# A change to a kernel

A Trainium2 kernel in raw Bass. Each change is traced through the code before it is run; then its result is given, and at the end why.

## The inputs

From the reference program:

~~~python
D_MODEL = 1024
BATCH = 1
SEQ = 128
DEPTH = 2
DEC_BATCH = 1
DEC_SEQ = 256
PAST_LEN = 128
GRID_W = 64
N_MIXERS = 2
N_A_LAYERS = (DEPTH + 1) // 2
N_B_LAYERS = DEPTH // 2
A_HEAD_DIM = 64
A_HEADS = D_MODEL // A_HEAD_DIM
A_KV_HEADS = 4
B_HEAD_DIM = 64
B_HEADS = D_MODEL // (2 * B_HEAD_DIM)
N_EXPERTS = 16
N_GROUPS = 4
EXPERTS_PER_GROUP = N_EXPERTS // N_GROUPS
TOP_K = 2
D_EXPERT = 512
N_MOD = 6
ROPE_THETA = 10000.0
Q_BLOCK = 128
EPS = 1e-6
kernel_name = 'hybrid_diffusion_gqa_diffattn_grouped_moe_step'
_drawn_inputs = setup_inputs
def setup_inputs(seed: int = 0) -> dict:
    key = jax.random.key(seed)
    ks = jax.random.split(key, 32)
    f32 = jnp.float32
    nrm = lambda k, shape, s: jax.random.normal(k, shape, f32) * s
    D = D_MODEL
    return {
        'x_prompt': nrm(ks[0], (BATCH, SEQ, D), 1.0),
        'x_sample': nrm(ks[1], (DEC_BATCH, DEC_SEQ, D), 1.0),
        'cache_k_a': nrm(ks[2], (DEC_BATCH, N_A_LAYERS, PAST_LEN, A_KV_HEADS, A_HEAD_DIM), 1.0),
        'cache_v_a': nrm(ks[3], (DEC_BATCH, N_A_LAYERS, PAST_LEN, A_KV_HEADS, A_HEAD_DIM), 1.0),
        'cache_k_b': nrm(ks[4], (DEC_BATCH, N_B_LAYERS, PAST_LEN, B_HEADS, 2, B_HEAD_DIM), 1.0),
        'cache_v_b': nrm(ks[5], (DEC_BATCH, N_B_LAYERS, PAST_LEN, B_HEADS, 2 * B_HEAD_DIM), 1.0),
        'c': nrm(ks[6], (DEC_BATCH, D), 1.0),
        'c_ctx': nrm(ks[7], (D,), 1.0),
        'w_mod': nrm(ks[8], (DEPTH, D, N_MOD * D), 0.5 * D ** -0.5),
        'b_mod': nrm(ks[9], (DEPTH, N_MOD * D), 0.02),
        'g_attn': 1.0 + nrm(ks[10], (DEPTH, D), 0.02),
        'g_ffn': 1.0 + nrm(ks[11], (DEPTH, D), 0.02),
        'w_qkv_a': nrm(ks[12], (N_A_LAYERS, D, (A_HEADS + 2 * A_KV_HEADS) * A_HEAD_DIM), D ** -0.5),
        'w_o_a': nrm(ks[13], (N_A_LAYERS, A_HEADS * A_HEAD_DIM, D), (A_HEADS * A_HEAD_DIM) ** -0.5),
        'g_q_a': 1.0 + nrm(ks[14], (N_A_LAYERS, A_HEAD_DIM), 0.02),
        'g_k_a': 1.0 + nrm(ks[15], (N_A_LAYERS, A_HEAD_DIM), 0.02),
        'w_qkv_b': nrm(ks[16], (N_B_LAYERS, D, 3 * D), D ** -0.5),
        'w_o_b': nrm(ks[17], (N_B_LAYERS, D, D), D ** -0.5),
        'lam_q1': nrm(ks[18], (N_B_LAYERS, B_HEAD_DIM), 0.1),
        'lam_k1': nrm(ks[19], (N_B_LAYERS, B_HEAD_DIM), 0.1),
        'lam_q2': nrm(ks[20], (N_B_LAYERS, B_HEAD_DIM), 0.1),
        'lam_k2': nrm(ks[21], (N_B_LAYERS, B_HEAD_DIM), 0.1),
        'g_sub_b': 1.0 + nrm(ks[22], (N_B_LAYERS, 2 * B_HEAD_DIM), 0.02),
        'w_router': nrm(ks[23], (D, N_EXPERTS), D ** -0.5),
        'b_router': nrm(ks[24], (N_EXPERTS,), 0.01),
        'w_gate': nrm(ks[25], (DEPTH, N_EXPERTS, D, D_EXPERT), D ** -0.5),
        'w_up': nrm(ks[26], (DEPTH, N_EXPERTS, D, D_EXPERT), D ** -0.5),
        'w_down': nrm(ks[27], (DEPTH, N_EXPERTS, D_EXPERT, D), D_EXPERT ** -0.5),
        'g_final': 1.0 + nrm(ks[28], (D,), 0.02),
    }
def setup_inputs(seed=0):
    import zlib
    import numpy as np
    out = dict(_drawn_inputs(seed))
    spreads = {}
    factors = {'g_attn': 2.943,
     'g_q_a': 8.0,
     'g_k_a': 3.014,
     'lam_q2': 2.893,
     'lam_k2': 2.685,
     'g_sub_b': 25.651,
     'g_final': 7.495,
     'cache_k_a': 8.0,
     'cache_v_a': 8.0,
     'cache_k_b': 8.0,
     'cache_v_b': 8.0}
    for name, (base, spread) in spreads.items():
        noise = np.random.default_rng([zlib.crc32(name.encode()), seed]).standard_normal(out[name].shape)
        drawn = base * np.exp(spread * noise) if base else spread * noise
        out[name] = __import__('jax').numpy.asarray(drawn.astype(out[name].dtype))
    for name, factor in factors.items():
        out[name] = (out[name] * factor).astype(out[name].dtype)
    return out
~~~

## The kernel

This version passes the check below. Parts that the changes do not touch are left out, as marked.

~~~python
from contextlib import ExitStack
import numpy as np
import concourse.bass as bass
from concourse import mybir
F32 = mybir.dt.float32
I32 = mybir.dt.int32
ALU = mybir.AluOpType
ACT = mybir.ActivationFunctionType
X = mybir.AxisListType.X
P = 128
D = 1024
NT = 3
KC = D // P
E = 16
NG = 4
GRID_W = 64
CAP = 64
XT = (2 * NT * P - 1) // CAP
# ... lines 19 to 22 left out
DEEP = 3
N_MOD = 6
# ... lines 25 to 27 left out
C_TOK = C_IOTA + CAP
# ... lines 29 to 50 left out
def params(i):
# ... lines 52 to 55 left out
    c[:, C_B:C_QK] = cols(i["b_mod"].reshape(2, N_MOD, D)[:, 0:2])
# ... lines 57 to 61 left out
    c[:, C_B2:C_BEFORE] = cols(i["b_mod"].reshape(2, N_MOD, D)[:, 3:5])
    return c
def shape_constants():
    c = np.zeros((P, C_N), np.float32)
    c[:, C_ID:C_ID + P] = np.eye(P)
    c[:, C_UP:C_UP + P] = np.triu(np.ones((P, P)))
    c[:, C_ONE:C_ONE + P] = 1.0
    inv = np.power(np.float32(10000.0), -np.arange(0, 32, 2, dtype=np.float32) / np.float32(32))
    for t in range(2):
        tok = np.arange(P) + P * t
        row = (tok // GRID_W).astype(np.float32)[:, None] * inv
        col = (tok % GRID_W).astype(np.float32)[:, None] * inv
        c[:, C_COS + 64 * t:C_COS + 64 * (t + 1)] = np.concatenate([np.cos(row)] * 2 + [np.cos(col)] * 2, 1)
        c[:, C_SIN + 64 * t:C_SIN + 64 * (t + 1)] = np.concatenate(
            [-np.sin(row), np.sin(row), -np.sin(col), np.sin(col)], 1)
    c[:, C_REVE:C_REVE + E] = E - np.arange(E)
    c[:, C_REVG:C_REVG + NG] = NG - np.arange(NG)
    c[:, C_THR:C_THR + 5] = CAP * np.arange(1, 6)
    c[:, C_IOTA:C_IOTA + CAP] = np.arange(1, CAP + 1)
    c[:, C_BEFORE:C_BEFORE + 16] = np.tril(np.ones((4, 4)), -1).reshape(-1)
    c[:, C_KEY:C_KEY + E] = np.where(np.arange(E) < DEEP, 1e5 - 1e4 * np.arange(E), E - 1 - np.arange(E))
    c[:, C_RANK:C_RANK + E] = RANK_AT
    c[:, C_TOK:C_TOK + NT] = np.arange(P)[:, None] + P * np.arange(NT)
    return c
def hybrid_step_kernel(nc, t_):
    with ExitStack() as ctx:
        def sb(name, shape, dt=F32):
            return ctx.enter_context(nc.sbuf_tensor(name, shape, dt))
        sems = {}
        def S(name):
            if name not in sems:
                sems[name] = ctx.enter_context(nc.semaphore(name))
            return sems[name]
        FIRST = dict(mod_ps=12, cols_turned=4, mod_sb=12, mod_stored=32, ld_gate_attn=32, ld_cache=32, xn_ready=3,
                     xn_turned=6, mod_bias=32, hT_dve=3, hT_act=3, qkv_done=9, qkv_copied=9, qk_ready=3, qk_turned=10, qkT_dve=5,
                     qkT_act=5, state_out=32, s_done=24, nm_ready=24, p_ready=24, p_turned=24, pT_act=24, pT_dve=24,
# ... lines 98 to 104 stand in the diff
        FIRST |= {f"{x}_main": E for x in ("gu", "silu", "h", "h_turned", "hT", "down")}
        FIRST |= dict(one_hot_main=E // 2, x_picked_main=E // 2 - 1, xT_main=E // 2 - 1, gu_half=E, down_half=E,
                      pick_one=2, row_one=2, turned_one=2, xT_one=2)
        def tile_sem(name, l):
            return S(f"{name}{l}") if name.endswith("_more") else S(name)
        def at(name, l, n):
            if name.endswith("_more"):
                return tile_sem(name, l), n
            return S(name), n + (FIRST[name] if l == 1 else 0)
        mod_d = nc.dram_tensor("mod_scratch", [2, 2, N_MOD * D], F32, kind="Internal").ap()
        h_d = nc.dram_tensor("h_scratch", [NT * P, D], F32, kind="Internal").ap()
        y_d = nc.dram_tensor("y_scratch", [TILES * CAP, D], F32, kind="Internal").ap()
# ... lines 117 to 122 stand in the diff
        cvec = sb("cvec", [P, 2, KC])
        colp = sb("colp", [P, 2, 2, KC])
        a1 = sb("a1", [P, 2, KC])
        rope_qk = sb("rope_qk", [P, 2, 2, 2, 64])
        small = sb("small", [P, 16])
        ss = sb("ss", [P, 64])
        rs = sb("rs", [P, 64])
        nm = sb("nm", [P, 2, 2])
        sm = sb("sm", [P, 4, 2])
        rsm = sb("rsm", [P, 4, 2])
        work = sb("work", [P, 19520])
        rti = sb("rti", [P, 6], I32)
        nxi = sb("nxi", [P, E], I32)
        idxi = sb("idxi", [P, E // 2], I32)
        eidi = sb("eidi", [P, E], I32)
        rkm = sb("rkm", [P, E * NT])
        rkq = sb("rkq", [P, E * NT])
        rkx = sb("rkx", [P, NT])
        PS = ctx.enter_context(nc.psum_tensor("PS", [P, 8, 512], F32))
        gcol = cf[:, C_G:C_B].rearrange("p (l k) -> p l k", l=2)
        bcol = cf[:, C_B:C_QK].rearrange("p (l m k) -> p l m k", l=2, m=2)
        gqk = cf[:, C_QK:C_SUB].rearrange("p (w d) -> p w d", w=2)
        gsub = cf[:, C_SUB:C_LAM]
        wr = cf[:, C_WR:C_BR].rearrange("p (k e) -> p k e", k=KC)
        br = cf[:, C_BR:C_G2]
        gcol2 = cf[:, C_G2:C_B2].rearrange("p (l k) -> p l k", l=2)
        bcol2 = cf[:, C_B2:C_BEFORE].rearrange("p (l m k) -> p l m k", l=2, m=2)
        w2 = modsb[:, 4:6, :].rearrange("p v (k e) -> p v k e", k=KC)
        shifted = modsb[:, 6:8, :].rearrange("p v (k e) -> p v k e", k=KC)
        colp2 = modsb[:, 8, 0:32].rearrange("p (v m k) -> p v m k", v=2, m=2)
        a2 = modsb[:, 8, 32:48].rearrange("p (v k) -> p v k", v=2)
        cbc = modsb[:, 8, 48:80].rearrange("p (v e) -> p v e", v=2)
# ... lines 155 to 162 left out
        qT = r1.rearrange("p (k n) -> p k n", k=KC)
        xn = r2.rearrange("p (t n) -> p t n", t=NT)
        q = xn
        k_ = r3.rearrange("p (t n) -> p t n", t=NT)
        oT = r3.rearrange("p (k n) -> p k n", k=KC)
        v = work[:, W_V:W_V + 4096].rearrange("p (t n) -> p t n", t=4)
        kc = gate_bc[:, 0, :]
        kT = work[:, W_KT:W_KT + 4096].rearrange("p (k n) -> p k n", k=KC)
        pr_ = work[:, W_P:W_P + 1536].rearrange("p (i m n) -> p i m n", i=2, m=2)
        gate_flat = gate_bc[:].rearrange("p a b -> p (a b)")
        ptt = gate_flat[:, 0:1536].rearrange("p (i m n) -> p i m n", i=2, m=2)
        zero = gate_flat[:, 1536:2048]
        lamv = gate_bc[:, 1, 0:256].rearrange("p (a b) -> p a b", a=4)
        sqo = work[:, W_SQ:W_SQ + 2 * P].rearrange("p (a b) -> p a b", a=2)
        sqb = work[:, W_KT:W_KT + 4096]
        tmp1 = work[:, W_P:W_P + 1024]
        tmp2 = work[:, W_P + 1024:W_P + 2048]
        hperm = r1.rearrange("p (t n) -> p t n", t=NT)
        gbc = work[:, W_V:W_V + 1024]
        junk = [work[:, W_R2 + 1024 * t:W_R2 + 1024 * (t + 1)] for t in range(NT)]
        hTr = work[:, W_V + 1024:W_V + 3072].rearrange("p (i b n) -> p i b n", i=2, b=2)
        sbc = work[:, W_KT:W_KT + 4096].rearrange("p (v m n) -> p v m n", v=2, m=2)
        W_E, W_S = 3072, 3072 + 3 * SLOT
        xTp = gate_flat[:, 0:1024].rearrange("p (k n) -> p k n", k=KC)
        sg = gate_flat[:, 1024:1536].rearrange("p (b n) -> p b n", b=2)
        hE = gate_flat[:, 1536:2048].rearrange("p (b n) -> p b n", b=2)
        xTx = work[:, W_S:W_S + 512].rearrange("p (k n) -> p k n", k=KC)
        hTt = work[:, W_S + 512:W_S + 1024].rearrange("p (b c n) -> p b c n", b=2, c=2)
        ys = work[:, W_S + 1024:W_S + 2560].rearrange("p (b n) -> p b n", b=3)
        hotp = work[:, W_S + 2560:W_S + 2944].rearrange("p (t n) -> p t n", t=NT)
        hot1 = modsb[:, 4:7, :]
# ... lines 194 to 200 stand in the diff
        ygate = [[ys[:, 0, :], ys[:, 1, :]], [ys[:, 2, :], modsb[:].rearrange("p a b -> p (a b)")[:, 0:512]]]
        gfin = ring[:, 3, 0:D]
        xrow = modsb[:].rearrange("p a b -> p (a b)")[:, 0:D]
        xro = modsb[:].rearrange("p a b -> p (a b)")[:, D:D + 512]
        rt = work[:, W_S + 3136:W_S + 4096]
# ... lines 206 to 212 stand in the diff
            def add(kind, l, j, s=None):
                nonlocal n
                jobs.append((kind, l, j, n % NSLOT if s is None else s))
                n += 1
            for j in (0, 2):
                add("mod", 0, j, j)
            add("qkv", 0, 0, 4)
            for j in (1, 3):
                add("mod", 0, j, j)
            n = 5
            for j in (1, 2):
                add("qkv", 0, j)
            for j in range(4, 12):
                add("mod", 0, j)
            for j in range(2):
                add("mod", 1, j)
            for kind, l, j, s in (("wo", 0, 0, 2), ("wo", 0, 1, 5), ("mod", 1, 2, 3), ("mod", 1, 3, 4)):
                add(kind, l, j, s)
            return jobs, n
        jobs, _ = plan()
        uses = [0] * (3 * DEEP)
        place = {}
        for kind, l, j, s in jobs:
            place[(kind, l, j)] = (s, uses[s])
            uses[s] += 1
        moe_base = [list(uses)]
        for s in range(3 * DEEP):
            uses[s] += len(range(s // 3, E, DEEP))
        jobs_b = ([("qkv", 1, j) for j in range(6)] + [("mod", 1, j) for j in range(4, 10)] +
                  [("wo", 1, j) for j in range(2)] + [("mod", 1, j) for j in (10, 11)])
        for (kind, l, j), s in zip(jobs_b, (3, 0, 1, 2, 4, 5, 3, 0, 1, 2, 4, 5, 3, 4, 0, 1)):
# ... lines 244 to 252 left out
        wqkv = [t_["w_qkv_a"][0], t_["w_qkv_b"][0]]
        wo = [t_["w_o_a"][0], t_["w_o_b"][0]]
        block = ctx.enter_context(nc.Block())
        @block.sync
        def _(sp):
            freed = [None] * NSLOT
            def load(kind, l, j):
# ... lines 260 to 263 left out
                src = {"mod": t_["w_mod"][l], "qkv": wqkv[l], "wo": wo[l]}[kind]
                if (kind, l, j) == ("qkv", 0, 0):
                    sp.dma_start(ring[:, s, 0:2048], src[j][:, 0:2048]).then_inc(w_ready[s], 16)
                    return
                sp.dma_start(ring[:, s, :], src[j]).then_inc(w_ready[s], 16)
            def part(l, i, m, half, before, e=None):
                w = (t_["w_gate"], t_["w_up"], t_["w_down"])[m]
# ... lines 271 to 276 left out
            def experts(l):
# ... lines 278 to 292 left out
                for s in range(NSLOT):
                    last = max(range(s // 3, E, DEEP))
                    freed[s] = at("gu_main" if s % 3 < 2 else "down_main", l, last + 1)
            sp.dma_start(cvec[:].rearrange("p v k -> p (v k)"), t_["cond"]).then_inc(S("ld_c"), 16)
            sp.dma_start(x[:, 0, :], t_["x_prompt"][0]).then_inc(S("ld_x"), 16)
            sp.dma_start(x[:, 1:3, :], t_["x_sample"][0].rearrange("(t p) n -> p t n", p=P)).then_inc(S("ld_x"), 16)
            for lo, hi in ((C_ID, C_UP), (C_G, C_QK)):
                sp.dma_start(cf[:, lo:hi], t_["params"][:, lo:hi]).then_inc(S("ld_par"), 16)
            for kind, l, j, _s in jobs:
                load(kind, l, j)
                if (kind, l, j) == ("qkv", 0, 0):
                    for lo, hi in ((C_UP, C_G), (C_QK, C_N)):
                        sp.dma_start(cf[:, lo:hi], t_["params"][:, lo:hi]).then_inc(S("ld_rest"), 16)
                if (kind, l, j) == ("mod", 0, 3):
                    s = place[("qkv", 0, 0)][0]
                    sp.dma_start(ring[:, s, 2048:4096], wqkv[0][0][:, 2048:4096]).then_inc(w_second[s], 16)
                    sp.dma_start(lamv.rearrange("p a b -> p (a b)"), t_["lam"]).then_inc(S("ld_lam"), 16)
            experts(0)
            for kind, l, j in jobs_b:
                if (kind, j) == ("qkv", 1):
                    sp.wait_ge(*at("ld_y2", 0, 32))
                if (kind, j) == ("qkv", 4):
                    sp.wait_ge(*at("x_moe", 0, 1))
# ... lines 316 to 319 left out
        def _(pool):
            def bc(ap1d):
                return ap1d.partition_broadcast(P)
            pool.memset(cs[:], 0.0).then_inc(S("cs_zero"), 1)
            pool.memset(zero, 0.0).then_inc(S("cs_zero"), 1)
            for l in range(2):
                pool.dma_start(mod_d[l], t_["b_mod"][l].partition_broadcast(2)).then_inc(S("mod_bias"), 32)
            def mod_store(l):
                pool.wait_ge(S("mod_bias"), 64)
                pool.wait_ge(*at("mod_sb", l, 12))
                for vec in range(2):
                    pool.dma_start(mod_d[l, vec].rearrange("(n g c) -> g n c", g=4, c=P)[:, 4:12, :],
                                   modsb[vec:P:32, 4:12, :], accum_op=ALU.add).then_inc(S("mod_stored"), 16)
            def row_bc(dst, l, vec, m, sem):
                pool.dma_start(dst, bc(mod_d[l, vec, m * D:(m + 1) * D])).then_inc(S(sem), 16)
            def cache(l):
                kk, vv = (t_["cache_k_a"], t_["cache_v_a"]) if l == 0 else (t_["cache_k_b"], t_["cache_v_b"])
                n = 256 if l == 0 else 1024
                fk = "p a b -> p (a b)" if l == 0 else "p a b c -> p (a b c)"
                pool.dma_start(kc[:, 0:n], kk[0, 0].rearrange(fk)).then_inc(S("ld_cache"), 16)
                pool.dma_start(v[:, 3, 0:n], vv[0, 0].rearrange("p a b -> p (a b)")).then_inc(S("ld_cache"), 16)
            def states(l):
                n = 256 if l == 0 else 1024
                pool.wait_ge(*at("qkv_copied", l, 9 if l == 0 else 18))
                pool.dma_start(t_[f"state_v{l}"], v[:, 0, 0:n]).then_inc(S("state_out"), 16)
                if l == 0:
                    pool.wait_ge(*at("qk_ready", 0, 1))
                pool.dma_start(t_[f"state_k{l}"], k_[:, 0, 0:n]).then_inc(S("state_out"), 16)
            def ffn_rows(l):
                pool.wait_ge(*at("o_done", l, 24))
                for vec in range(2):
                    row_bc(gate_bc[:, vec, :], l, vec, 2, "ld_gate_attn")
                pool.dma_start(gbc, bc(t_["g_ffn"][l])).then_inc(S("ld_rows"), 16)
                for vec in range(2):
                    row_bc(sbc[:, vec, 0, :], l, vec, 3, "ld_rows")
                    row_bc(sbc[:, vec, 1, :], l, vec, 4, "ld_rows")
            def store_h(l):
                for t in range(NT):
                    pool.wait_ge(*at("h_ready", l, t + 1))
                    pool.dma_start(h_d[P * t:P * (t + 1), :], hperm[:, t, :]).then_inc(S("h_stored"), 16)
            def gather_x(l, pair):
                pool.wait_ge(*at("idx_ready", l, pair))
                if pair > 1:
                    pool.wait_ge(*at("x_picked_main", l, pair - 1))
                elif l == 0:
                    pool.wait_ge(S("cols_turned"), 5)
                pool.indirect_dma_start(xrow, None, h_d,
                                        bass.IndirectOffsetOnAxis(ap=idxi[:, pair:pair + 1], axis=0)
                                        ).then_inc(S("x_rows"), 16)
            def moe_dmas(l):
# ... lines 370 to 387 stand in the diff
                pool.wait_ge(*at("more_stored", l, 1))
                for t in range(NT):
                    for k in range(2):
# ... lines 391 to 396 stand in the diff
            states(0)
            pool.wait_ge(S("cs_zero"), 2)
            pool.dma_start(y_d[(E - 2) * CAP:].rearrange("r n -> (r n)").rearrange("(p c n) -> p c n", p=P, n=512),
                           zero.unsqueeze(1).to_broadcast([P, XT + 2, 512])).then_inc(S("y_cleared"), 16)
            pool.wait_ge(*at("mod_stored", 0, 32))
            pool.wait_ge(S("y_cleared"), 16)
            ffn_rows(0)
            store_h(0)
            moe_dmas(0)
            pool.wait_ge(*at("x_moe", 0, 1))
            pool.wait_ge(*at("joined", 0, NT - 1))
            cache(1)
            states(1)
            mod_store(1)
            pool.wait_ge(*at("mod_stored", 1, 32))
            ffn_rows(1)
            store_h(1)
            moe_dmas(1)
            for n, t in enumerate((1, 0, 2)):
                pool.wait_ge(S("y_ready"), n + 1)
                dst = t_["y_prompt"] if t == 0 else t_["y_sample"][P * (t - 1):P * t, :]
                pool.dma_start(dst, yk[0][:, t, :]).then_inc(S("y_out"), 16)
            pool.wait_ge(S("y_out"), 16 * NT)
        steps = [(t, pr) for t in range(NT) for pr in range(8)]
        MOD_BEFORE = [(0, 4), (0, 5), (0, 6)]
        MOD_WITHIN = ({i: slot for i, slot in zip(range(0, 26, 3), [(0, j) for j in range(7, 12)] + [(1, j) for j in range(4)])},
                      {i: (1, j) for i, j in zip(range(1, 24, 3), range(4, 12))})
        SUB_AT = 19
        SUB_HEADS = {20: (0, 3), 21: (3, 6), 22: (6, 8), 23: (8, 10), 24: (10, 12), 25: (12, 14), 26: (14, 16)}
        def pT_bank(l, i, m):
            return 4 + m if l == 0 else 4 + i % 2
        def blocks_of(t):
            return [0] if t == 0 else [1, 2, 3]
        def kcols(t):
            return slice(0, P) if t == 0 else slice(P, 4 * P)
# ... lines 432 to 443 left out
        def _(pe):
# ... lines 445 to 448 left out
            def mod_slot(l, j):
# ... lines 450 to 454 left out
                for k in range(KC):
                    for g in range(4):
                        mm = pe.matmul(PS[32 * g:32 * g + 32, 7, 0:P], cs[:, k, :],
                                       ring[:, s, 512 * k + P * g:512 * k + P * (g + 1)], start=(k == 0), stop=(k == KC - 1))
# ... lines 459 to 473 left out
            def first_projection():
                s = slot_ready("qkv", 0, 0)
                for half in range(2):
                    if half:
                        pe.wait_ge(w_second[s], 16)
                    for t in range(NT):
                        pe.wait_ge(*at("hT_act" if half else "hT_dve", 0, t + 1))
                        for k in range(4 * half, 4 * half + 4):
                            if t == 2 and k == 2:
                                turn_cols(0, 6, (1, 3))
                            mm = pe.matmul(PS[:, 2 * t, :], hT[:, k, P * t:P * (t + 1)], ring[:, s, 512 * k:512 * (k + 1)],
# ... lines 485 to 493 left out
            def add_rows(l, t):
                pe.wait_ge(*at("r_ready", l, t))
                for g in range(2):
                    mm = pe.matmul(PS[:, JOIN[t] + g, :], ident, yk[0][:, t, 512 * g:512 * (g + 1)], start=False,
# ... lines 498 to 500 left out
            def project(l, kind, nslots, lhs, ready, within=None, first=0):
                for j in range(first, nslots):
                    s = slot_ready(kind, l, j)
                    for t in range(NT):
# ... lines 505 to 509 left out
                        for k in range(KC):
                            if within:
                                within(j, t, k)
                            mm = pe.matmul(PS[:, 2 * t, :], lhs[:, k, P * t:P * (t + 1)], ring[:, s, 512 * k:512 * (k + 1)],
# ... lines 514 to 525 left out
            def next_transposes(j, t, k):
                if j == 0 and k == KC - 2 and t < 2:
                    if t == 1:
                        pe.wait_ge(S("x_kept"), 1)
                    norm_transposes(1, t + 1)
            def qk_transposes(l):
                pe.wait_ge(*at("ld_cache", l, 32))
                if l == 1:
                    pe.wait_ge(S("x_kept"), 2)
# ... lines 535 to 661 left out
            def ranks(l):
                pe.wait_ge(*at("oh_ready", l, 1))
                pe.matmul(PS[:, 2, 0:48], upper, R(0, 48), start=True, stop=False)
                pe.matmul(PS[:, 2, 16:48], ones, R(0, 32), start=False, stop=False)
                pe.matmul(PS[:, 2, 32:48], ones, R(0, 16), start=False, stop=True).then_inc(S("ranks"), 1)
                for t in range(NT):
                    mm = pe.matmul(PS[:, 3, 0:16], ones, R(16 * t, 16), start=(t == 0), stop=(t == NT - 1))
                mm.then_inc(S("ranks"), 1)
            def experts(l):
# ... lines 671 to 674 left out
                def pick_one(e):
# ... lines 676 to 678 left out
                    for t in range(NT):
                        for g in range(2):
                            mm = pe.matmul(PS[CAP * g:CAP * (g + 1), 0, :], hotp[:, t, CAP * e:CAP * (e + 1)],
# ... lines 682 to 690 left out
                def index_pair(pair):
                    pe.wait_ge(*at("one_hot_main", l, pair + 1))
                    if pair > 1:
                        pe.wait_ge(*at("xT_main", l, pair - 1))
                    hot = hot1 if pair == 1 else hotp
# ... lines 696 to 699 left out
                def turn_pair(pair):
                    pe.wait_ge(*at("idx_ready", l, pair))
                    pe.wait_ge(*at("x_rows", l, 16 * pair))
# ... lines 703 to 705 left out
                def pick_further(e, nth):
                    pe.wait_ge(*at("one_hot_more", l, nth + e))
                    for t in range(NT):
                        for g in range(2):
                            mm = pe.matmul(PS[CAP * g:CAP * (g + 1), 4, :], hotx[:, t, :], hperm[:, t, 512 * g:512 * (g + 1)],
# ... lines 711 to 722 left out
                def gate_up(b, e, nth, between=None):
# ... lines 724 to 728 left out
                    for k in range(KC):
# ... lines 730 to 734 left out
                        for g in range(2):
                            mm = pe.matmul(PS[64 * g:64 * g + 64, 4 * b + 1, :],
                                           xTx[:, k, :] if b else xTp[:, k, CAP * (e % 2):CAP * (e % 2 + 1)],
# ... lines 738 to 742 left out
                def turn_w():
                    pe.wait_ge(*at("hot_scaled", l, 1))
                    for i in range(2):
                        for t in range(NT):
                            for g in range(2):
                                mm = pe.matmul(PS[CAP * g:CAP * (g + 1), 4 + i, P * t:P * (t + 1)],
                                               hotp[:, t, CAP * i:CAP * (i + 1)], ident, start=True, stop=True)
                    mm.then_inc(S("w_turned"), 1)
                def join(i):
                    pe.wait_ge(*at("wT_ready", l, 1))
                    for t in range(NT):
                        vec = min(t, 1)
                        pe.wait_ge(*at("y_gated", l, 3 + vec if i else 2))
                        for g in range(2):
                            mm = pe.matmul(PS[:, JOIN[t] + g, :], wT[i][CAP * g:CAP * (g + 1), P * t:P * (t + 1)],
                                           ygate[vec][i][CAP * g:CAP * (g + 1), :], start=(i == 0 and t == 0),
# ... lines 759 to 856 left out
        def _(dve):
            chain = [0]
            def link(ins):
                chain[0] += 1
                ins.then_inc(S("dve_chain"), 1)
                dve.wait_ge(S("dve_chain"), chain[0])
# ... lines 863 to 867 left out
            def rstd(n, inv_n, o=0):
                roots[0] += 1
                dve.tensor_scalar(rs[:, o:o + n], ss[:, o:o + n], inv_n, EPS, ALU.mult, ALU.add).then_inc(S("var_ready"), 1)
# ... lines 871 to 874 left out
            def norm_attn(l, t):
                dve.wait_ge(*at("sq_attn", l, t + 1))
                rstd(1, 1.0 / D, t)
                src = summed(t) if l and t else x[:, t, :]
                dve.tensor_scalar(xn[:, t, :], src, rs[:, t:t + 1], None, ALU.mult).then_inc(S("xn_ready"), 1)
            def cols(l, bank, js):
# ... lines 881 to 891 left out
                ks = slice(4 * j0, 4 * j1)
# ... lines 893 to 929 left out
            def norm_rope_a(w, src, nh, name):
                dve.wait_ge(S("q_squared" if w == 0 else "k_squared"), NT)
                link(dve.tensor_reduce(ss[:, 0:NT * nh], by_head(sqb[:, 3072 * w:3072 * w + NT * nh * 64], NT * nh), X, ALU.add))
# ... lines 933 to 1002 left out
            def sub_var(o, n):
                dve.wait_ge(S("o_squared"), o + n)
                roots[0] += 1
                dve.tensor_scalar(rs[:, o:o + n], ss[:, o:o + n], 1.0 / P, EPS, ALU.mult, ALU.add).then_inc(S("var_ready"), 1)
# ... lines 1007 to 1039 left out
            def attn_to_ffn(l):
                dve.wait_ge(*at("ld_gate_attn", l, 32))
                if l == 1:
                    dve.wait_ge(S("x_kept"), 2)
# ... lines 1044 to 1085 left out
            def norm_ffn(l, t):
                turned_x(l, t)
                dve.wait_ge(*at("sq_ffn", l, t + 1))
                rstd(1, 1.0 / D, t)
# ... lines 1090 to 1098 left out
            def one_hot(out, ranks):
                return dve.tensor_tensor(out, cf[:, C_IOTA:C_IOTA + CAP].unsqueeze(1).unsqueeze(1).to_broadcast(out.shape),
# ... lines 1101 to 1104 left out
            def route(l):
                dve.wait_ge(*at("logits", l, NT))
                oh = R(0, 48)
                sg_ = R(48, 48)
                p6 = R(144, 72).rearrange("p (g c) -> p g c", g=12)
                t3 = lambda ap, n: ap.rearrange("p (t e) -> p t e", t=n)
                oh1, oh2 = R(216, 48), R(264, 48)
                cnt = R(688 + 114, 16)
                gs, gm, ing, t0 = R(360, 12), R(372, 3), R(375, 12), R(387, 12)
                place4 = t3(R(416, 48), 12)
                cand2 = R(748, 192)
                cmp_ = R(818, 80)
# ... lines 1117 to 1124 left out
                beats, ties = R(556, 192).rearrange("p (g i j) -> p g i j", g=12, i=4), cand2.rearrange("p (g i j) -> p g i j", g=12, i=4)
# ... lines 1126 to 1154 left out
                key, nxe = R(O_KEY, E), R(O_NXE, E)
# ... lines 1156 to 1162 left out
                link(dve.tensor_reduce(R(O_POS, E), ahead, X, ALU.add))
                link(dve.tensor_tensor(takes, R(O_POS, E).unsqueeze(1).to_broadcast(sq),
# ... lines 1165 to 1178 left out
            def places(l):
                sq = [P, E, E]
                pos = R(O_POS, E)
# ... lines 1182 to 1184 left out
                link(dve.tensor_tensor(ahead, ahead, R(O_NXE, E).unsqueeze(1).to_broadcast(sq), ALU.mult))
                link(dve.tensor_reduce(R(O_BASE, E), ahead, X, ALU.add))
            def rows(l):
                oh = R(0, 48)
                t3 = lambda ap, n: ap.rearrange("p (t e) -> p t e", t=n)
                oh1, oh2 = R(216, 48), R(264, 48)
                cand = R(312, 48)
                vv, cc = R(400, 6), R(406, 6)
                sm3, rk = R(412, 3), R(416, 48)
                rr, bs, jj, tl = R(464, 6), R(470, 6), R(476, 6), R(482, 6)
                cmp_ = R(556, 80)
                thr = cf[:, C_THR:C_THR + 5]
                for k, o in enumerate((oh1, oh2)):
                    link(dve.tensor_tensor(cand, o, R(48, 48), ALU.mult))
# ... lines 1199 to 1203 left out
                for k, o in enumerate((oh1, oh2)):
                    link(dve.tensor_tensor(t3(cand, 3), t3(o, 3), rkm[:].rearrange("p (e t) -> p t e", t=NT), ALU.mult))
                    link(dve.tensor_reduce(rr[:, 3 * k:3 * k + 3], t3(cand, 3), X, ALU.add))
                    for row, of in ((bs, O_BASE), (cc, O_POS)):
                        link(dve.tensor_tensor(t3(cand, 3), t3(o, 3), R(of, E).unsqueeze(1).to_broadcast([P, 3, E]), ALU.mult))
                        link(dve.tensor_reduce(row[:, 3 * k:3 * k + 3], t3(cand, 3), X, ALU.add))
                e6, valid = R(O_E6, 6), R(O_VALID, 6)
                for i in range(2):
                    link(dve.scalar_tensor_tensor(e6, cc, float(E - 1 + i), small[:, 8:14], ALU.is_equal, ALU.mult))
                    link(dve.tensor_tensor(wq[:, :, i], e6[:, 0:3], e6[:, 3:6], ALU.add))
# ... lines 1214 to 1224 left out
                link(dve.scalar_tensor_tensor(rr, jj, -float(CAP), rr, ALU.mult, ALU.add))
                link(dve.scalar_tensor_tensor(tl, tl, float(CAP), rr, ALU.mult, ALU.add))
                link(dve.scalar_tensor_tensor(tl, tl, -1.0, valid, ALU.add, ALU.mult))
                dve.tensor_copy(rti[:], tl).then_inc(S("rows_ready"), 1)
            def experts(l):
# ... lines 1230 to 1237 left out
                def take_index(pair):
                    dve.wait_ge(*at("idx_main", l, pair))
                    dve.tensor_copy(idxi[:, pair:pair + 1], PS[:, 6, 0:1]).then_inc(S("idx_ready"), 1)
# ... lines 1241 to 1246 left out
                def scale_hot():
                    h4 = hotp.rearrange("p t (i n) -> p t i n", i=2)
                    dve.tensor_tensor(h4, h4, wq.unsqueeze(3).to_broadcast([P, NT, 2, CAP]), ALU.mult).then_inc(S("hot_scaled"), 1)
# ... lines 1250 to 1265 left out
                def turn_one():
                    dve.wait_ge(*at("turned_one", l, 2))
                    dve.tensor_copy(xTp[:, :, CAP:2 * CAP].rearrange("p (g c) n -> p c g n", g=2),
                                    PS[:, 6, :].rearrange("p (c g n) -> p c g n", c=4, g=2)).then_inc(S("xT_one"), 1)
                def first_further(e):
                    link(dve.tensor_scalar(rkx[:], rkq[:, NT * e:NT * (e + 1)], -float(CAP), None, ALU.add))
# ... lines 1272 to 1277 left out
                def further(e):
                    nx = dve.value_load(nxi[0:1, e:e + 1], min_val=0, max_val=5)
                    with dve.If(nx > 0):
                        with dve.Fori(0, nx):
# ... lines 1282 to 1287 left out
                            dve.tensor_scalar(rkx[:], rkx[:], -float(CAP), None, ALU.add).then_inc(tile_sem("rank_more", l), 1)
# ... lines 1289 to 1293 left out
                        dve.nop()
                def main(e):
                    pair = e // 2 + 1
                    last = pair == E // 2
                    if e % 2 == 0 and e and not last:
                        take_index(pair)
                        if pair == E // 2 - 1:
                            scale_hot()
                    gated(0, e + 1)
                    if e == E - 2:
                        take_w()
                    if e == 0:
                        take_index(1)
                        take_one()
                    if e % 2 == 0 and pair + 1 < E // 2:
                        hot_pair(l, pair + 1, rkq)
                    if e < E - 3:
                        first_further(e + 1)
                    if e % 2 and not last:
                        take_pair(pair)
                    take_hT(0, e + 1, 2 if e < E - 1 else 0)
                    if e == 0:
                        turn_one()
                ranks_in_order(l)
                if l == 0:
                    dve.wait_ge(S("mod_stored"), 32)
                hot_pair(l, 1, rkq)
                dve.wait_ge(*at("nx_ready", l, 1))
                first_further(0)
                places(l)
                expert(0)
                if l == 0:
# ... lines 1326 to 1331 stand in the diff
                        keep_gated(l, 0)
            def keep_gated(l, i):
                dve.wait_ge(*at("down_main", l, E - 1 + i))
# ... lines 1335 to 1351 stand in the diff
                    link(last)
                    link(dve.tensor_tensor(x[:, 0, :], x[:, 0, :], yk[0][:, 0, :], ALU.add))
            def add_first(l):
                dve.wait_ge(*at("joined_first", l, 1))
                done(dve.tensor_tensor(x[:, 0, :], x[:, 0, :], summed(0), ALU.add), *at("x_moe", l, 1))
# ... lines 1357 to 1362 stand in the diff
            dve.wait_ge(S("ld_x"), 32)
            for t in range(NT):
                norm_attn(0, t)
            dve.wait_ge(S("ld_par"), 32)
            cols(0, 6, (0,))
            for t in range(NT):
                hT_even(0, t)
            cols(0, 6, (1,))
            dve.wait_ge(S("ld_rest"), 32)
            dve.wait_ge(S("ld_lam"), 16)
            lam0 = 0.8 - 0.6 * float(np.exp(-0.3))
            for i in range(2):
                link(dve.tensor_tensor(lamv[:, 2 * i, :], lamv[:, 2 * i, :], lamv[:, 2 * i + 1, :], ALU.mult))
                link(dve.tensor_reduce(small[:, i:i + 1], lamv[:, 2 * i, :], X, ALU.add))
            dve.tensor_scalar(gsub, gsub, 1.0 - lam0, None, ALU.mult).then_inc(S("lam_dots"), 1)
            dve.wait_ge(S("lam_exp"), 1)
            link(dve.tensor_tensor(small[:, 4:5], small[:, 3:4], small[:, 2:3], ALU.subtract))
            link(dve.tensor_scalar(small[:, 4:5], small[:, 4:5], -lam0, None, ALU.add))
            rope_tables()
            qk_norm_rope(0)
            qk_even(0)
            attention(0)
            oT_even(0, range(NT))
            attn_to_ffn(0)
            route(0)
            experts(0)
            weighted(0, 0)
            keep_gated(0, 1)
            add_first(0)
            weighted(0, 1)
            norm_attn(1, 0)
            hT_even(1, 0)
# ... lines 1395 to 1419 left out
        def _(act):
            def square(tag, dst, t, src=None):
                act.activation(dst, x[:, t, :] if src is None else src, ACT.Square,
                               accum_out=ss[:, t:t + 1]).then_inc(S(f"sq_{tag}"), 1)
# ... lines 1424 to 1426 left out
            def scale_y(l, t):
                act.wait_ge(*at(f"ld_y{t}", l, 32))
                act.activation(yk[0][:, t, :], yk[0][:, t, :], ACT.Identity, scale=small[:, 8 + t:9 + t]).then_inc(S("y_scaled"), 1)
# ... lines 1430 to 1498 left out
            def square_o(i):
# ... lines 1500 to 1503 left out
                act.activation(sqo[:, i % 2, :], q[:, t, P * pr:P * (pr + 1)], ACT.Square,
                               accum_out=ss[:, 8 * t + pr:8 * t + pr + 1]).then_inc(S("o_squared"), 1)
# ... lines 1506 to 1537 left out
            def route(l):
                for t in range(NT):
# ... lines 1540 to 1542 left out
                    act.activation(junk[t], x[:, t, :], ACT.Square, accum_out=ss[:, t:t + 1]).then_inc(S("sq_ffn"), 1)
# ... lines 1544 to 1547 left out
                act.activation(R(48, 48), R(48, 48), ACT.Sigmoid).then_inc(S("sig_ready"), 1)
            def experts(l):
# ... lines 1550 to 1552 left out
                act.copy(xTp[:, :, 0:CAP].rearrange("p (g c) n -> p c g n", g=2),
# ... lines 1554 to 1560 left out
                act.copy(ss[0:1, 20:21], cf[0:1, 0:1]).then_inc(S("y_main"), 1)
                act.copy(ss[0:1, 21:22], cf[0:1, 0:1]).then_inc(tile_sem("y_more", l), 1)
                act.copy(ss[0:1, 22:23], cf[0:1, 0:1]).then_inc(tile_sem("y_stored_more", l), HALVES)
# ... lines 1564 to 1568 left out
                y_rows = y_d.rearrange("(c s) (g n) -> c g s n", s=CAP, g=2)
                def take_y(b, buf, nth, c, sem):
# ... lines 1571 to 1574 left out
                    for g in range(2):
                        act.dma_start(rows[:, g].rearrange("a s n -> (a s) n"),
                                      ys[CAP * g:CAP * (g + 1), buf, :]).then_inc(sem, 16)
# ... lines 1578 to 1601 left out
                act.copy(ss[0:1, 23:24], cf[0:1, 0:1]).then_inc(S("more_stored"), 1)
                silu(0, E)
                act.activation(ss[0:1, 24:25], cf[0:1, C_ONE:C_ONE + 1], ACT.Sqrt)
# ... lines 1605 to 1617 left out
            for l in range(2):
# ... lines 1619 to 1627 left out
                else:
                    take_qkv(1, range(6))
                qk_odd(l)
                attention(l)
                oT_odd(l, (0, 1))
                if l == 1:
                    root(8, 16)
                oT_odd(l, (2,))
                route(l)
                experts(l)
                if l == 0:
                    act.wait_ge(*at("x_moe", 0, 1))
                    square("attn", k_[:, 0, :], 0)
                    hT_odd(1, (0,))
                    for t in range(1, NT):
                        act.wait_ge(*at("joined", 0, t))
                        square("attn", k_[:, t, :], t, summed(t))
                        if t == 1:
                            scale_y(0, 2)
                        act.wait_ge(*at("xn_ready", 1, t + 1))
                        act.copy(x[:, t, :], summed(t)).then_inc(S("x_kept"), 1)
                        hT_odd(1, (t,))
                else:
                    for n, t in enumerate((1, 0, 2)):
                        act.wait_ge(*(at("joined", 1, t) if t else at("x_moe", 1, 1)))
                        square("attn", yk[1][:, t, :], t, summed(t) if t else None)
_INS = ['x_prompt', 'x_sample', 'cache_k_a', 'cache_v_a', 'cache_k_b', 'cache_v_b', 'c', 'c_ctx', 'w_mod', 'b_mod',
        'g_attn', 'g_ffn', 'w_qkv_a', 'w_o_a', 'g_q_a', 'g_k_a', 'w_qkv_b', 'w_o_b', 'lam_q1', 'lam_k1', 'lam_q2',
        'lam_k2', 'g_sub_b', 'w_router', 'b_router', 'w_gate', 'w_up', 'w_down', 'g_final']
_OUTS = [("y_prompt", (128, 1024)), ("y_sample", (256, 1024)), ("state_k0", (128, 256)), ("state_v0", (128, 256)),
         ("state_k1", (128, 1024)), ("state_v1", (128, 1024))]
# ... lines 1659 to 1665 stand in the diff
    laid |= {n: chunks_kp(given[n]) for n in ("w_qkv_a", "w_qkv_b")}
    for n in ("w_gate", "w_up", "w_down"):
        w = given[n]
        laid[n] = np.ascontiguousarray(np.moveaxis(w.reshape(w.shape[:2] + (-1, P, w.shape[-1])), 2, 3)).reshape(w.shape[:2] + (P, SLOT))
    laid["cond"] = np.ascontiguousarray(np.concatenate([given["c_ctx"].reshape(P, KC), given["c"][0].reshape(P, KC)], 1))
    laid["params"] = params(given)
    laid["lam"] = np.tile(np.concatenate([given[f"lam_{n}"][0] for n in ("q1", "k1", "q2", "k2")]), (P, 1))
    gone = ("c", "c_ctx", "g_attn", "g_q_a", "g_k_a", "g_sub_b", "lam_q1", "lam_k1", "lam_q2", "lam_k2", "w_router", "b_router")
    for name, a in [(n, laid.get(n, given[n])) for n in _INS if n not in gone] + [(n, laid[n]) for n in ("cond", "params", "lam")]:
        arrays[f"in_{name}_dram"] = a
        tensors[name] = nc.dram_tensor(f"in_{name}_dram", a.shape, mybir.dt.from_np(a.dtype), kind="ExternalInput").ap()
    for name, shape in _OUTS:
        tensors[name] = nc.dram_tensor(f"out_{name}_dram", shape, F32, kind="ExternalOutput").ap()
    hybrid_step_kernel(nc, tensors)
    r = _run(nc, [arrays], core_ids=[0])
    y_p, y_s, k_a, v_a, k_b, v_b = (r.results[0][f"out_{n}_dram"] for n, _ in _OUTS)
    return (y_p.reshape(1, 128, 1024), y_s.reshape(1, 256, 1024), k_a.reshape(1, 1, 128, 4, 64),
            v_a.reshape(1, 1, 128, 4, 64), k_b.reshape(1, 1, 128, 8, 2, 64), v_b.reshape(1, 1, 128, 8, 128))
~~~

## The check

Each version is built for the chip and then run in the instruction-level simulator with its race detector on. The run must end, and the outputs must be finite and agree with the reference within bounds. A version can fail by a data race, a semaphore race, a deadlock, NaN or inf, wrong values, a read of memory that it has not written, or a refusal by the build. The simulator fills memory that was never written with NaN and refuses most reads of bytes that still belong to an earlier tile. The race detector takes semaphore waits and drains, with what follows from them, as order. Queue order serves between TensorE's matmuls and transposes, except in the row-tile case below; on another engine it does not order a compute instruction's write after an earlier compute instruction's read, whatever the distance. It also counts as data races, when nothing orders them, two engines on one PSUM bank and 32-partition quadrant, reads included; two matmuls from different row tiles of one tiling mode into one bank and quadrant; and two Pool instructions in which different Q7 cores both read or both write the same 16 partitions, the cores being counted from each operand's start partition. A wait on an engine's compute instruction covers its earlier compute instructions. Most reads of SBUF or PSUM bytes last written under another tensor's name are refused, padding included.

## Change 1, to the kernel above

~~~diff
--- before.py
+++ after.py
@@ -98,7 +98,7 @@
                      o_done=24, o_copied=24, o_ready=3, o_turned=6, oT_dve=3, oT_act=3, wo_done=6, wo_copied=6, x_attn=6,
                      sq_attn=3, sq_ffn=3, ld_rows=80, ld_gate_ffn=32, h_ready=3, hr_turned=6, hr_dve=3,
                      hr_act=3, logits=3, lg_ready=1, sig_ready=1, oh_ready=1, ranks=2, nx_ready=1, order_ready=1, ranks_ready=1, rows_ready=1,
-                     x_moe=1, y_main=E - 1, y_gated=4, x_kept=2, r_ready=2, ld_gate_join=64, y_stored0=16 * (E - 2), y_stored1=16 * (E - 2),
+                     x_moe=1, y_main=E - 1, y_gated=4, x_kept=2, r_ready=2, y_stored0=16 * (E - 2), y_stored1=16 * (E - 2),
                      more_stored=1, hot_scaled=1, w_turned=1, wT_ready=1, joined=2, joined_first=1, ld_y0=32, ld_y1=32,
                      ld_y2=32, y_scaled=3, h_stored=48, idx_main=E // 2 - 1, idx_ready=E // 2 - 1,
                      x_rows=16 * (E // 2 - 1))
@@ -117,6 +117,7 @@
         ring = sb("ring", [P, NSLOT, SLOT])
         x = sb("x", [P, NT, D])
         gate_bc = sb("gate_bc", [P, 2, D])
+        gate_ffn = sb("gate_ffn", [P, 2, D])
         cf = sb("cf", [P, C_N])
         modsb = sb("modsb", [P, 12, P])
         cs = sb("cs", [P, KC, 32])
@@ -194,7 +195,6 @@
         hotx = work[:, W_S + 2944:W_S + 3136].rearrange("p (t n) -> p t n", t=NT)
         wE = [ring[:, 0:3, :], ring[:, 3:6, :], work[:, W_E:W_S].rearrange("p (m n) -> p m n", m=3)]
         yk = [ring[:, 4 + k, 0:3072].rearrange("p (t n) -> p t n", t=NT) for k in range(2)]
-        gate_ffn = [ring[:, 4 + vec, 3072:4096] for vec in range(2)]
         wT = [xTx.rearrange("p k n -> p (k n)")[:, 0:NT * P], modsb[:].rearrange("p a b -> p (a b)")[:, D:D + NT * P]]
         JOIN = (2, 4, 6)
         gate_join = work[:, W_S + 3136:W_S + 4160].rearrange("p (v n) -> p v n", v=2)
@@ -206,7 +206,7 @@
         def R(a, n):
             return rt[:, a:a + n]
         O_KEY, O_NXE, O_POS, O_BASE, O_E6, O_VALID = 720, 736, 752, 768, 784, 790
-        wq = R(796, 6).rearrange("p (t i) -> p t i", t=NT)
+        wq = ss[:, 32:38].rearrange("p (t i) -> p t i", t=NT)
         ahead, takes = (work[:, W_S + 256 * i:W_S + 256 * (i + 1)].rearrange("p (a b) -> p a b", a=E) for i in range(2))
         def plan():
             jobs, n = [], 0
@@ -370,18 +370,11 @@
                 pool.wait_ge(*at("h_stored", l, 48))
                 for pair in range(1, E // 2):
                     gather_x(l, pair)
-                if l == 1:
-                    pool.wait_ge(*at("gu_main", 1, E - 2))
-                    pool.dma_start(gfin, bc(t_["g_final"])).then_inc(S("ld_gate_ffn"), 16)
+                    if pair == 1:
+                        for vec in range(2):
+                            row_bc(gate_ffn[:, vec, :], l, vec, 5, "ld_gate_ffn")
                 pool.wait_ge(*at("gu_main", l, E - 2))
                 pool.wait_ge(*at("down_main", l, E - 2))
-                for vec in range(2):
-                    for g in range(2):
-                        col = 5 * D + 512 * g
-                        pool.dma_start(gate_join[CAP * g:CAP * (g + 1), vec, :],
-                                       mod_d[l, vec, col:col + 512].partition_broadcast(CAP)).then_inc(S("ld_gate_join"), 16)
-                for vec in range(2):
-                    row_bc(gate_ffn[vec], l, vec, 5, "ld_gate_ffn")
                 pool.wait_ge(*at("rows_ready", l, 1))
                 for par in range(2):
                     pool.wait_ge(*at(f"y_stored{par}", l, 16 * (E - 2)))
@@ -391,6 +384,8 @@
                         pool.indirect_dma_start(yk[k][:, t, :], None, y_d,
                                                 bass.IndirectOffsetOnAxis(ap=rti[:, NT * k + t:NT * k + t + 1], axis=0)
                                                 ).then_inc(S(f"ld_y{t}"), 16)
+                if l == 1:
+                    pool.dma_start(gfin, bc(t_["g_final"])).then_inc(S("ld_gfin"), 16)
             pool.wait_ge(S("lam_dots"), 1)
             cache(0)
             mod_store(0)
@@ -1326,6 +1321,13 @@
                     cols(1, 3, (0, 1))
                 expert(1)
                 rows(l)
+                dve.wait_ge(*at("rows_ready", l, 1))
+                dve.wait_ge(*at("ld_gate_ffn", l, 32))
+                for vec in range(2):
+                    for g in range(2):
+                        side = slice(CAP * g, CAP * (g + 1))
+                        ins = dve.tensor_copy(gate_join[side, vec, :], gate_ffn[side, vec, 512 * g:512 * (g + 1)])
+                link(ins)
                 for e in range(2, E):
                     expert(e)
                     if e == E - 2:
@@ -1335,17 +1337,14 @@
                 dve.wait_ge(*at(f"y_stored{i}", l, 16 * (E - 2)))
                 if i == 0:
                     dve.wait_ge(*at("more_stored", l, 1))
-                    dve.wait_ge(*at("ld_gate_join", l, 64))
                 for vec in range(2):
                     dve.tensor_tensor(ygate[vec][i], PS[:, 1 if i else 3, :], gate_join[:, vec, :],
                                       ALU.mult).then_inc(S("y_gated"), 1)
             def weighted(l, t):
                 dve.wait_ge(*at("y_scaled", l, t + 1))
-                if t == 0:
-                    dve.wait_ge(*at("ld_gate_ffn", l, 48 if l else 32))
                 link(dve.scalar_tensor_tensor(yk[0][:, t, :], yk[1][:, t, :], small[:, 11 + t:12 + t],
                                               yk[0][:, t, :], ALU.mult, ALU.add))
-                last = dve.tensor_tensor(yk[0][:, t, :], yk[0][:, t, :], gate_ffn[min(t, 1)], ALU.mult)
+                last = dve.tensor_tensor(yk[0][:, t, :], yk[0][:, t, :], gate_ffn[:, min(t, 1), :], ALU.mult)
                 if t:
                     last.then_inc(S("r_ready"), 1)
                 else:
@@ -1357,6 +1356,8 @@
             def last_norm(t):
                 dve.wait_ge(S("sq_attn"), 2 * NT + 1 + (1, 0, 2).index(t))
                 rstd(1, 1.0 / D, t)
+                if t == 1:
+                    dve.wait_ge(S("ld_gfin"), 16)
                 dve.scalar_tensor_tensor(yk[0][:, t, :], summed(t) if t else x[:, 0, :], rs[:, t:t + 1], gfin,
                                          ALU.mult, ALU.mult).then_inc(S("y_ready"), 1)
             link(dve.memset(small[:], 0.0))
@@ -1659,7 +1660,7 @@
 def kernel(**inputs):
     import concourse.bacc as _bacc
     from concourse.bass_utils import run_bass_kernel_spmd as _run
-    nc = _bacc.Bacc("TRN2", target_bir_lowering=False, num_devices=1)
+    nc = _bacc.Bacc("TRN2", target_bir_lowering=False, num_devices=1, dynamic_dma_scratch_size=8192)
     arrays, tensors = {}, {}
     given = {n: np.ascontiguousarray(inputs[n]) for n in _INS}
     laid = {n: chunks(given[n]) for n in ("w_mod", "w_o_a", "w_o_b")}
~~~

### Trace

1. Hunks in order.
 - FIRST: `ld_gate_join=64` is dropped.
 - New SBUF tensor `gate_ffn` [128, 2, 1024] fp32; the old list of `ring[:, 4 + vec, 3072:4096]` slices goes.
 - `wq` moves from `R(796, 6)` to `ss[:, 32:38]`.
 - Pool `moe_dmas`: the `gfin` load moves to the end on its own semaphore `ld_gfin`; the `gate_ffn` rows load after gather 1; the four `gate_join` DMAs go.
 - DVE `experts`: after `rows(l)`, four copies from `gate_ffn` to `gate_join`.
 - DVE `keep_gated`, `weighted`: two waits go, one index changes form.
 - DVE `last_norm`: a wait on `ld_gfin` at t == 1.
 - Bacc: `dynamic_dma_scratch_size=8192`.

2. Space. `gate_ffn` takes 2 × 1024 × 4 = 8192 bytes per partition, and no tensor shrinks, because the old slices were views of `ring`. The Trainium skill's SBUF page puts the descriptor scratch at 16 KiB per partition. If the new argument sizes that area, 8192 bytes return, so the change is net zero. The full sum cannot be formed, as C_N and several constants are left out. No growth remains to overflow with.

3. Does a half-size ring starve a Pool DMA? The largest printed shape is the y clear: XT = (768 − 1)//64 = 11, so [128, 13, 512], which is 1664 runs, about 104 per engine over 16 engines. Among the others are broadcasts to 128 partitions, 128-row gathers and the 4 × 8 accumulate. The new `row_bc` loads are 128 rows each, replacing loads of similar size. 8192 bytes on each of 16 partitions hold 8192 descriptors of 16 bytes per ring group, well above 1664. How the builder splits the ring is not printed; the numbers leave room.

4. `wq` in `ss`. The shape `[P, 6]` rearranged to (t, i) = (3, 2) is the same. Writers are `link(dve.tensor_tensor(wq[:, :, i], ...))` for i = 0, 1, so all six columns are filled. The reader is `scale_hot` in main(12), where pair = 7 = E//2 − 1. Who else touches columns 32 to 37? `norm_rope_a` reduces into `ss[:, 0:NT*nh]`, up to 48 columns with 16 heads, in layer 0 before routing and on DVE under `link`. ACT writes columns t < 3, `8 * t + pr` up to 23, and 20 to 24 of partition 0. None lies in 32 to 37 during the experts. Layer 1 rewrites `wq` long after `hot_scaled` was passed to PE and came back through the transposed weights. Nothing overwrites it between write and read.

5. Why it had to move: `gate_join` is `work[W_S+3136:W_S+4160]` and `rt` is `work[W_S+3136:W_S+4096]`, so the DVE copies overwrite all of R. What in R still has a reader after `rows`? PE's `ranks` read R(0,48) before `places`; ACT's sigmoid of R(48,48) precedes the selection. Within `rows` every step is covered by a link except the last, `dve.tensor_copy(rti[:], tl).then_inc(S("rows_ready"), 1)`, which reads R(482,6). The added `dve.wait_ge(*at("rows_ready", l, 1))` waits for 1 in layer 0 and 2 in layer 1, one increment per layer, so that write after read is closed by a real wait. The printed later code uses `rkx`, `rkq`, `nxi`, `rti`, `small`, `idxi`, none in R. `key` ends in `route`, and `nxe`, pos and base end in `places` and `rows`. Lines 1250 to 1265, 1282 to 1287 and 1289 to 1293 are left out and cannot be checked.

6. The last 64 columns, W_S+4096 to W_S+4160, end at 3072 + 12288 + 4160 = 19520 with SLOT = 4096, exactly the width of `work`. Earlier attention users there would be finished: `experts` follows `route`, which waits for `logits`.

7. Copy operands. For g = 0 the side is partitions 0–63 with source columns 0–511; for g = 1 partitions 64–127 with columns 512–1023. The removed DMA put `5*D + 512*g` on the same partitions, so the values agree. Start partitions 0 and 64, fp32, SBUF to SBUF, one input: legal on VectorE. The four outputs are disjoint, and `link(ins)` waits for the last, which under the check's rule covers the earlier three. `keep_gated` comes later, so dropping `ld_gate_join` leaves no unordered read.

8. Loading `gate_ffn`, layer 0. Pool has waited for `mod_stored` 32 before `ffn_rows(0)`, so row m = 5 of `mod_d` is complete. Each `row_bc` adds 16, giving 32. DVE waits for 32: both loads in full. Nothing earlier uses the tensor.

9. Can that new DVE wait deadlock? Pool issues the rows after `gather_x(l, 1)`, which needs `idx_ready` 1, from `take_index(1)` in main(0), inside `expert(0)`. In layer 0 it also needs `cols_turned` 5, and DVE itself calls `cols(1, 3, (0, 1))` before `expert(1)`; the wait inside is left out, but PE's transposes for it come before DVE gets past it. DVE's wait follows `expert(1)` and `rows`. The rows precede gather 2, so Pool does not stand at `idx_ready` 2 or `x_picked_main` 1 with them unissued. No cycle.

10. Layer 1 reload: does it race with layer-0 readers? `weighted(0, 2)` increments `r_ready` to 2; PE's `add_rows` waits for it; `joined` follows, and Pool waits for `at("joined", 0, NT - 1)` before `cache(1)`, far ahead of `moe_dmas(1)`. Earlier DVE reads, by `weighted` 0 and 1 and the four copies, are covered by the same chain. The layer-1 threshold is 32 + 32 = 64 against 32 + 32 increments. The `gfin` increment that once shared this semaphore has moved, so 64 is met only by the intended four DMAs.

11. `gfin` = `ring[:, 3, 0:D]`. Slot 3 carries the gate weights of experts 1, 4, 7, 10, 13. Its load now comes after `gu_main` E − 2 = 14 and `more_stored`, stricter than before. No SP load into slot 3 follows in layer 1. The reader order is (1, 0, 2), per `.index(t)`, so the wait at t == 1 precedes all three reads; 16 is one DMA's full count.

12. `weighted` without its wait: `gate_ffn[:, min(t, 1), :]` is [128, 1024], the old shape, and DVE saw `ld_gate_ffn` full in `experts`. `yk` lies in ring slots 4 and 5, columns 0–3071, untouched. One semaphore leaves and one arrives.

13. Weighing. The riskiest new access is the DVE overwrite of R by `gate_join`, closed by the wait on `rows_ready` together with `wq` moved to `ss[:, 32:38]`. The reload of `gate_ffn` is closed by `joined`. What stays uncertain is the space total and unseen readers of R. The forecast is a pass.

Verdict before the run: it passes the check (chance of passing: 86 in 100).

### Result

The version passed the check. It also gave the right result on a Trainium2 chip.

## Why change 1 passed

A near version failed with a data race:

~~~text
RaceCondition: Single-core race (core 0)
WRITE(work) without proper synchronization with prior op READ(work) which is DVE instruction #335, but this WRITE is only synchronized with DVE instructions through #334.
Prior Instruction I-7895 : DVE TensorCopy wait:S[dve_chain]>=100 out=[dt.int32@rti_set:[[6, 128], [1, 6]]] in=[dt.float32@work_set+18978:[[19520, 128], [1, 6]]]  update:S[rows_ready]++1
Current Instruction I-7897 : DVE TensorCopy wait:S[ld_gate_ffn]>=32 out=[dt.float32@work_set+18496:[[19520, 64], [1, 512]]] in=[dt.float32@gate_ffn_set:[[2048, 64], [1, 512]]] 
~~~

From that version to this one:

~~~diff
--- before.py
+++ after.py
@@ -1322,4 +1322,5 @@
                 expert(1)
                 rows(l)
+                dve.wait_ge(*at("rows_ready", l, 1))
                 dve.wait_ge(*at("ld_gate_ffn", l, 32))
                 for vec in range(2):
~~~

The place most likely to break is the move of the `gate_join` fill from Pool DMAs to DVE copies. `gate_join` is `work[:, W_S + 3136:W_S + 4160]` and `rt` is `work[:, W_S + 3136:W_S + 4096]`, so the copies overwrite R. The last reader of R in `rows` is `dve.tensor_copy(rti[:], tl).then_inc(S("rows_ready"), 1)`, which is not linked.

The line that keeps it right is `dve.wait_ge(*at("rows_ready", l, 1))`. The near version lacks only that line, and its message names the pair. I-7895 reads `work_set+18978`, six columns; I-7897 writes `work_set+18496`, 512 columns, which run to 19007 and cover 18978 to 18983. The difference 482 is `tl = R(482, 6)`. The write was ordered only through DVE instruction #334, while the read is #335.

The deciding rule is the check's: queue order on an engine other than TensorE does not order a compute instruction's write after an earlier compute instruction's read. The removed DMAs sat behind Pool's `gu_main` and `down_main` waits for count 14 (experts 0 to 13), which DVE's `rows` precedes.

The second protection is `wq` in `ss[:, 32:38]`: at `R(796, 6)` the copies would overwrite it before `scale_hot` reads it (not run).

The trace in hindsight. Step 5 decided it: it found the overlap, the unlinked reader R(482,6) and the wait that closes the pair; the near run confirms exactly this. Step 4 rightly kept `wq` out of the overwritten range.

Step 11 is right in "Its load now comes after `gu_main` E − 2 = 14 and `more_stored`, stricter than before": the old load also waited for `gu_main` E − 2, and the later waits, `more_stored` among them, make the new load stricter. The count 14 covers experts 0 to 13, which includes slot 3's last user, 13.

Steps 2 and 3 rest on a guess about what the new Bacc argument sizes; steps 5 and 9 rest partly on left-out lines. The pass settles the space doubt and the unseen readers of R for this check; the chip result was right as well.

To carry over. When a buffer's fill moves from a late DMA to an earlier copy on the engine that last read the bytes beneath it, find that last read and check that a semaphore wait or an explicit drain, not queue order, separates it from the copy; then check that every value still needed has left the overlap.
